# A change to a kernel

A Trainium2 kernel in raw Bass. Each change is traced through the code before it is run; then its result is given, and at the end why.

## The inputs

From the reference program:

~~~python
D_MODEL = 1024
BATCH = 1
SEQ = 128
DEPTH = 2
DEC_BATCH = 1
DEC_SEQ = 256
PAST_LEN = 128
GRID_W = 64
HEAD_DIM = 64
A_HEADS = 4
A_KV = 2
WINDOW = 128
B_HEADS = 4
B_KV = 2
Q_BLOCK = 128
ROPE_THETA = 10000.0
ROPE_QUARTER = HEAD_DIM // 4
SSM_HEADS = 8
SSM_HEAD_DIM = 64
D_SSM = SSM_HEADS * SSM_HEAD_DIM
SSM_GROUPS = 2
SSM_STATE = 64
CONV_W = 3
CHUNK = 128
XBC_DIM = D_SSM + 2 * SSM_GROUPS * SSM_STATE
D_MIX = A_HEADS * HEAD_DIM + B_HEADS * HEAD_DIM + D_SSM
IN_SIZES = (A_HEADS * HEAD_DIM, A_KV * HEAD_DIM, A_KV * HEAD_DIM,
            B_HEADS * HEAD_DIM, B_KV * HEAD_DIM, B_KV * HEAD_DIM,
            D_SSM, XBC_DIM, 2 * SSM_HEADS)
D_IN = (A_HEADS + 2 * A_KV + B_HEADS + 2 * B_KV) * HEAD_DIM + D_SSM + XBC_DIM + 2 * SSM_HEADS
N_EGROUPS = 4
EXPERTS_PER_GROUP = 4
N_EXPERTS = N_EGROUPS * EXPERTS_PER_GROUP
TOP_K_IN_GROUP = 2
D_EXPERT = 256
EPS = 1e-6
kernel_name = 'hymba_prefix_diffusion_step'
f32 = jnp.float32
~~~

The reference program's inputs, by name, type and shape:

~~~text
x_prompt: float32 [1, 128, 1024]
x_sample: float32 [1, 256, 1024]
cache_a_k: float32 [1, 2, 128, 2, 64]
cache_a_v: float32 [1, 2, 128, 2, 64]
cache_b_k: float32 [1, 2, 128, 2, 64]
cache_b_v: float32 [1, 2, 128, 2, 64]
state_ssm_fwd: float32 [1, 2, 8, 64, 64]
state_ssm_bwd: float32 [1, 2, 8, 64, 64]
c: float32 [1, 1024]
c_ctx: float32 [1024]
norm1_g: float32 [2, 1024]
norm2_g: float32 [2, 1024]
final_norm_g: float32 [1024]
w_ada: float32 [2, 1024, 6144]
b_ada: float32 [2, 6144]
w_in: float32 [2, 1024, 2320]
a_sink: float32 [2, 4]
q_norm_g: float32 [2, 64]
k_norm_g: float32 [2, 64]
conv_w: float32 [2, 3, 768]
conv_b: float32 [2, 768]
dt_bias: float32 [2, 2, 8]
a_log: float32 [2, 2, 8]
d_skip: float32 [2, 8]
ssm_norm_g: float32 [2, 512]
w_out: float32 [2, 1024, 1024]
w_router_group: float32 [2, 1024, 4]
b_router_group: float32 [2, 4]
w_router_expert: float32 [2, 1024, 16]
b_router_expert: float32 [2, 16]
w_gate: float32 [2, 16, 1024, 256]
w_up: float32 [2, 16, 1024, 256]
w_down: float32 [2, 16, 256, 1024]
~~~

## The kernel

This version passes the check below. Parts that the changes do not touch are left out, as marked.

~~~python
from contextlib import ExitStack
import numpy as np
import concourse.bass as bass
from concourse import mybir
from concourse.alu_op_type import AluOpType as ALU
ACT = mybir.ActivationFunctionType
F32 = mybir.dt.float32
F32R = mybir.dt.float32r
BF16 = mybir.dt.bfloat16
I32 = mybir.dt.int32
AX = mybir.AxisListType
P = 128
DEPTH, D, SEQ, DEC = 2, 1024, 128, 256
KD = D // P
TILES = (SEQ + DEC) // P
TOK = TILES * P
HD = 64
# ... lines 18 to 21 left out
OFF_B, OFF_Z, OFF_XBC, OFF_DT = 512, 1024, 1536, 2304
NG, EPG, FE = 4, 4, 256
NE = NG * EPG
# ... lines 25 to 27 left out
PIECE = 2048
RING = 8
HELD = 3
SPLITS = 3
# ... lines 32 to 34 left out
N_PROW = 92
T_DTB, T_AL, T_DSK, T_SINK, T_BG, T_BE, T_GQK = 0, 16, 32, 40, 44, 48, 64
# ... lines 37 to 46 stand in the diff
names = ["ident", "incl_f", "incl_b", "after", "before", "iota"]
C_AT = {n: P * i for i, n in enumerate(names)}
# ... lines 49 to 58 left out
    key = np.arange(DEC)[None, :]
# ... lines 60 to 71 left out
def columns(i):
    def col(v):
        return v.reshape(-1, P).T
    parts = []
    for l in range(DEPTH):
        parts += [col(i[n][l]) for n in ("norm1_g", "norm2_g", "b_ada", "conv_w", "conv_b", "ssm_norm_g")]
# ... lines 78 to 88 stand in the diff
    for l in range(DEPTH):
        for name, at in (("dt_bias", T_DTB), ("a_log", T_AL), ("d_skip", T_DSK), ("a_sink", T_SINK),
                         ("b_router_group", T_BG), ("b_router_expert", T_BE)):
            v = i[name][l].reshape(-1)
            tab[:, l, at:at + v.size] = v
# ... lines 94 to 100 stand in the diff
        for d, name in enumerate(("state_ssm_fwd", "state_ssm_bwd")):
            h0[:, l, d, :] = i[name][0, l].reshape(SG, 4, HD, 64).transpose(0, 3, 1, 2).reshape(P, 2 * P)
    t[:, AT_TAB:AT_WR], t[:, AT_WR:AT_CV] = tab.reshape(P, -1), wr.reshape(P, -1)
    t[:, AT_CV:AT_CK], t[:, AT_CK:AT_H0], t[:, AT_H0:] = cv.reshape(P, -1), ck.reshape(P, -1), h0.reshape(P, -1)
# ... lines 105 to 125 left out
UNITS = [u for e in range(NE + 1) for u in
         ([("gua", e), ("gub", e)] if e < NE else []) + ([("down", e - 1)] if e else [])]
UNIT_AT = {u: n for n, u in enumerate(UNITS)}
# ... lines 129 to 147 stand in the diff
def layer_steps(l):
    ada = [("ada", l, t, k) for t in (1, 2) for k in range(KD)]
    ahead = [("ada", l + 1, 0, k) for k in range(KD)] if l + 1 < DEPTH else []
# ... lines 151 to 157 left out
    at = heads.index(("scores", 2))
    heads[at:at] = [("ssm_off", 1)]
    at = heads.index(("scores", 3))
    heads[at:at] = [("ssm_off", 2)]
    at = heads.index(("scores", 4))
    heads[at:at] = [("wsplit", 0)]
    at = heads.index(("scores", 2))
# ... lines 165 to 167 left out
    for i, h in enumerate(heads):
        s.append(h)
        want = min(len(rest), len(rest) * (i + 1) * 3 // (len(heads) * 2)) if i < len(heads) // 3 else \
            len(rest) // 2 + (len(rest) - len(rest) // 2) * (i + 1 - len(heads) // 3) // (len(heads) - len(heads) // 3)
# ... lines 172 to 181 stand in the diff
    late = set()
    more_pieces = []
# ... lines 184 to 210 left out
        return key[0] in ("gua", "gub", "down")
# ... lines 212 to 216 left out
    for n, key in enumerate(pieces):
        if key in late:
# ... lines 219 to 230 left out
        for n, key in enumerate(more_pieces):
            key = (key[0], l, *key[1:])
            place[key], in_slot[key] = HELD + n % (RING - HELD), n // (RING - HELD) + 1
    with ExitStack() as ctx:
# ... lines 235 to 240 left out
        def counter():
            n = [0]
            def more():
# ... lines 244 to 247 left out
        with ExitStack() as shared:
            hT = sb("hT", [P, KD, TOK], c=shared)
# ... lines 250 to 254 left out
        pcol = sb("pcol", [P, N_PCOL])
        par = sb("par", [P, N_PARAMS])
        tab = par[:, AT_TAB:AT_WR].rearrange("p (l n) -> p l n", l=DEPTH)
        wr = par[:, AT_WR:AT_CV].rearrange("p (l k n) -> p l k n", l=DEPTH, k=KD)
# ... lines 259 to 274 left out
        flag = sb("flag", [P, DEPTH], I32)
# ... lines 276 to 320 left out
        with moe:
            splits.append(sb("split2", [P, 2, PIECE], F32R, c=moe))
            h_hi = sb("h_hi", [P, TILES, KD, P], F32R, c=moe)
            h_lo = sb("h_lo", [P, TILES, KD, P], F32R, c=moe)
            sel = sb("sel", [P, TILES, NG, P], F32R, c=moe)
            selT = sb("selT", [P, NG, TOK], F32R, c=moe)
            y_hi = sb("y_hi", [P, NG, D], F32R, c=moe)
# ... lines 328 to 334 stand in the diff
            rt = sb("rt", [P, 24, TILES, NG], c=moe)
# ... lines 336 to 342 stand in the diff
        ring_full = [sem(f"ring{b}_full") for b in range(RING)]
        pieces_used = sem("pieces_used")
        units_spent = sem("units_spent")
        out_spent = sem("out_spent")
        const_in, pcol_in, par_in = (sem(n) for n in ("const_in", "pcol_in", "par_in"))
        x_in = [sem(f"x_in{half}") for half in range(2)]
        dve_step, act_step, pool_step = (sem(n) for n in ("dve_step", "act_step", "pool_step"))
# ... lines 350 to 353 left out
        sig, per = {}, {}
        dve_steps, act_steps, pool_steps = counter(), counter(), counter()
# ... lines 356 to 366 left out
        more_sig = [{n: sem(f"more{l}_{n}") for n in ("sel", "sgl", "yhi", "whi", "wlo", "hthi", "sq", "fold")} for l in range(DEPTH)]
# ... lines 368 to 374 left out
        def more(key):
# ... lines 376 to 380 left out
        def fill(key, b=None):
            if b is None:
                turn[0] = (turn[0] + 1) % 7
                b = turn[0]
            n_reads, n_fills = (more_reads[key[1]], more_fills[key[1]]) if more(key) else (reads, fills)
            before = n_reads[b]
            n_reads[b] += 1
            n_fills[b] += 1
            uses[key], read_at[key] = (b, n_fills[b]), n_reads[b]
            return read_sem(key), before
# ... lines 391 to 394 left out
        def bank(key):
            return psum[:, uses[key][0], :]
        def filled(key):
            return full_sem(key), 1
        def full(key):
            return full_sem(key), uses[key][1]
        def was_read(key):
            return read_sem(key), 1
        def taken(key):
            return read_sem(key), read_at[key]
# ... lines 405 to 408 left out
        def modulated(l, n, c):
            at = 2 * l + n
            if at in (0, 2 * DEPTH):
                return sig["h"], (20 if at else 0) + c + 1
            return (sig["h_by_act"], 4 * (at - 1) + c // 2 + 1) if c % 2 else (sig["h"], KD + 4 * (at - 1) + c // 2 + 1)
# ... lines 414 to 440 left out
        def _(pe):
            ident = c_("ident")
            def ada(l, t, k):
# ... lines 444 to 448 left out
                for q in range(4):
                    last = pe.matmul(psum[32 * q:32 * q + 32, 7, :], silu_c[:, k, :], w[:, q * 512:(q + 1) * 512],
                                     start=(k == 0), stop=(k == KD - 1), skip_group_check=True,
                                     tile_position=(0, 32 * q))
# ... lines 453 to 457 left out
            def ada_turn(l, t):
# ... lines 459 to 476 left out
            def first(j):
# ... lines 478 to 480 left out
                pe.wait_ge(*fill(key, 7))
# ... lines 482 to 485 left out
                last.then_inc(*filled(key))
                used_with(key, key)
            def first_turn(j):
                pe.wait_ge(*taken(("first", 0, j)))
                key = ("firstT", 0, j)
                pe.wait_ge(*fill(key, 7))
                for i in range(2):
                    last = pe.matmul(psum[:, 7, 2 * i:2 * i + 2], ada_rows[:, i * P:(i + 1) * P], pcol[:, R_QUADS:R_QUADS + 2],
                                     start=True, stop=True, skip_group_check=True)
                last.then_inc(*filled(key))
            first(0)
            first_turn(0)
            first(1)
            def moe(l, kind, arg):
                if kind == "weights":
                    p = arg[0]
                    pe.wait_ge(sig["cw"], per["cw"] * l + 1)
                    pe.wait_ge(*fill(("cwT", l, p)))
                    dst = bank(("cwT", l, p))
                    for m in range(TILES):
                        last = pe.matmul(dst[0:2 * EPG, 0:NG * P], cw_parts[:, m, :, :].rearrange("p i j -> p (i j)"),
                                         sel[:, m, :, :].rearrange("p g s -> p (g s)"),
                                         start=(m == 0), stop=(m == TILES - 1))
                    last.then_inc(*filled(("cwT", l, p)))
                    for g in range(NG):
                        pe.wait_ge(*fill(("selT", l, p, g)))
                        dst = bank(("selT", l, p, g))
                        for m in range(TILES):
                            last = pe.transpose(dst[:, m * P:(m + 1) * P], sel[:, m, g, :].bitcast(F32), ident)
                        last.then_inc(*filled(("selT", l, p, g)))
                    pe.wait_ge(*taken(("cwT", l, p)))
                    pe.wait_ge(*fill(("cwg", l, p)))
                    dst = bank(("cwg", l, p))
                    for g in range(NG):
                        last = pe.matmul(dst[:, g * EPG:(g + 1) * EPG], cwT[:, g * P:(g + 1) * P],
                                         pcol[0:2 * EPG, R_PARTS:R_PARTS + EPG], start=True, stop=True)
                    last.then_inc(*filled(("cwg", l, p)))
# ... lines 523 to 538 stand in the diff
                        last.then_inc(*filled(("xg", l, p, t, i)))
                elif kind in ("gua", "gub"):
                    p, e = arg
                    g = e // EPG
                    half = 1 if kind == "gub" else 0
# ... lines 544 to 551 left out
                    if not half:
                        pe.wait_ge(*fill(("gu", l, p, e), 4 + e % 2))
# ... lines 554 to 612 left out
            for l in range(DEPTH):
                for step in STEPS[l]:
# ... lines 615 to 682 left out
                    elif kind == "turn_qk":
# ... lines 684 to 687 left out
                        for t in range(2):
                            pe.wait_ge(*fill(("qkT", l, m, t)))
                            dst = bank(("qkT", l, m, t))
                            for i in range(3):
                                at = t * OFF_B + i * P
# ... lines 693 to 779 left out
                    elif kind == "scores":
# ... lines 781 to 799 left out
                        if m:
                            for kv in range(NKV):
                                last = pe.matmul(dsts[kv][:, DEC:TOK], qkT[half[kv], 3 * t + i, m * P:(m + 1) * P],
                                                 ckT[half[kv], l, t, :], start=False, stop=True,
                                                 skip_group_check=True)
# ... lines 805 to 821 left out
                    elif kind == "values":
# ... lines 823 to 829 left out
                        for c in range(chunks):
                            for kv in range(NKV):
                                at = t * OFF_B + 384 + kv * HD
# ... lines 833 to 846 left out
                    elif kind == "wout":
                        for n, (half, part) in enumerate(OUT_UNITS):
# ... lines 849 to 857 left out
                            for c in range(4 * half, 4 * half + 4):
                                cols = slice((c % 4) * P, (c % 4 + 1) * P)
                                if part:
                                    pe.wait_ge(*fill(("wout", l, c)))
                                dst = bank(("wout", l, c))
                                for k in range(4):
                                    for i, (w, x) in enumerate(((hi, a_hi), (hi, a_lo), (lo, a_hi))):
                                        last = pe.matmul(dst[:, 0:TOK], w[:, k, cols], x[:, k, :],
                                                         start=(part == 1 and k == 0 and i == 0),
                                                         stop=(part == 0 and k == 3 and i == 2))
                                if not part:
                                    last.then_inc(*filled(("wout", l, c)))
# ... lines 870 to 900 stand in the diff
                        dst = bank(("rank", l))
                        every = TILES * NG
                        goh = rt[:, 0, :, :].rearrange("p m g -> p (m g)")
                        pe.matmul(dst[:, 0:every], c_("before"), goh, start=True, stop=False, skip_group_check=True)
# ... lines 905 to 908 left out
                        last.then_inc(*filled(("rank", l)))
                    elif kind == "flag":
                        pe.wait_ge(sig["flag"], l + 1)
# ... lines 912 to 926 left out
        def _(sp):
# ... lines 928 to 930 left out
            def load(key):
                dst = slot(key)
                kind, l, at = key[0], key[1], key[2:]
# ... lines 934 to 986 left out
        def _(act):
# ... lines 988 to 1025 left out
            def norm(l, n):
# ... lines 1027 to 1032 left out
                at = 2 * l + n
                if at in (0, 2 * DEPTH):
                    return
                for c in range(1, KD, 2):
                    if c < 4:
                        act.wait_ge(sig["hx"], 2 * at)
# ... lines 1039 to 1044 left out
            def moe(l, kind, arg):
                if kind == "weights":
                    p = arg[0]
                    if p:
                        act.wait_ge(*full(("sc", l, p - 1, KD - 1)))
                    key = ("cwT", l, p)
                    act.wait_ge(*full(key))
                    act.copy(cwT, bank(key)[0:2 * EPG, :]).then_inc(*was_read(key))
                    for g in range(NG):
                        key = ("selT", l, p, g)
                        act.wait_ge(*full(key))
# ... lines 1056 to 1067 stand in the diff
                    src = bank(("gu", l, p, e))
# ... lines 1069 to 1075 stand in the diff
                    if n >= SPLITS:
                        act.wait_ge(*done[unit_key(l, p, n - SPLITS)])
                    elif p:
                        act.wait_ge(*full(("sc", l, p - 1, KD - 1)))
                    elif n == 0:
                        act.wait_ge(*full(("hrow", l, TILES - 1, 1)))
                    act.copy(splits[n % SPLITS][:, 0, :], slot(key)).then_inc(raised("whi", l, p), 1)
                elif kind == "turn_hid":
# ... lines 1084 to 1087 left out
                    act.copy(hidT[:, e % 2, :], src[:, 0:2 * P]).then_inc(raised("hthi", l, p), 1)
# ... lines 1089 to 1099 left out
            for l in range(DEPTH):
                for step in STEPS[l]:
# ... lines 1102 to 1235 left out
                    elif kind == "gate_norm":
# ... lines 1237 to 1243 left out
                        act.activation(nrm[:, 27:30], nrm[:, 27:30], ACT.Exp, scale=-0.5).then_inc(sig["yrs"], 1)
# ... lines 1245 to 1251 left out
                    elif kind == "wsplit":
                        if arg[0]:
                            for b in range(len(BLOCKS)):
                                act.wait_ge(*taken(("values", l, b)))
                            act.copy(o_hi, oT).then_inc(sig["ohi"], 1)
                        out_hi(l, arg[0])
                    elif kind == "wout":
# ... lines 1259 to 1278 stand in the diff
                    elif kind == "more":
                        with act.If(over != 0):
                            for kind, *arg in more_steps():
                                moe(l, kind, arg)
                            for c in range(KD):
                                act.wait_ge(*taken(("sc", l, PASSES - 1, c)))
# ... lines 1285 to 1290 left out
        def _(dve):
            tt, ts, stt = dve.tensor_tensor, dve.tensor_scalar, dve.scalar_tensor_tensor
# ... lines 1293 to 1399 left out
            def first_of(out, eq, scratch, mi):
                iota4 = c_("iota", 4).unsqueeze(1).to_broadcast((P, TILES, 4))
                stt(scratch, eq, -100.0, iota4, ALU.mult, ALU.add).then_inc(dve_step, 1)
                dve.wait_ge(dve_step, dve_steps())
                dve.tensor_reduce(mi, scratch, AX.X, ALU.min).then_inc(dve_step, 1)
                dve.wait_ge(dve_step, dve_steps())
                return tt(out, scratch, mi.to_broadcast((P, TILES, 4)), ALU.is_equal)
            def select(l, p, slots):
# ... lines 1408 to 1410 left out
                ins.then_inc(raised("sel", l, p), 1)
            def moe(l, kind, arg):
                if kind == "select":
                    p = arg[0]
                    if p:
                        dve.wait_ge(*full(("cwg", l, p - 1)))
                        select(l, p, rt[:, 18 + p, :, :])
                elif kind == "weights":
                    key = ("cwg", l, arg[0])
                    dve.wait_ge(*full(key))
                    src = bank(key)
# ... lines 1422 to 1431 stand in the diff
                    if e >= 2:
                        dve.wait_ge(*full(("hidT", l, p, e - 2)))
# ... lines 1434 to 1440 stand in the diff
                    tt(lo, slot(unit_key(l, p, n)), hi.bitcast(F32), ALU.subtract).then_inc(raised("wlo", l, p), 1)
                elif kind == "turn_hid":
# ... lines 1443 to 1445 left out
                    tt(hidT_lo[:, e % 2, :], bank(key)[:, 0:2 * P], hidT[:, e % 2, :].bitcast(F32), ALU.subtract)\
                        .then_inc(*was_read(key))
                elif kind == "down":
                    p, e = arg
                    if e % EPG == EPG - 1:
                        g = e // EPG
                        for half in range(2):
                            key = ("yg", l, p, g, half)
                            part = slice(half * 512, (half + 1) * 512)
                            dve.wait_ge(raised("yhi", l, p), times("yhi", l, p, 2 * g + half + 1))
                            tt(y_lo[:, g, part], psum[:, uses[key][0], :],
                                             y_hi[:, g, part].bitcast(F32), ALU.subtract).then_inc(*was_read(key))
# ... lines 1458 to 1460 left out
            for l in range(DEPTH):
                for step in STEPS[l]:
# ... lines 1463 to 1472 left out
                            dve.tensor_copy(ident_b, c_("ident"))
                            dve.tensor_copy(sides[:, 0, :], c_("after"))
                            dve.tensor_copy(sides[:, 1, :], c_("before"))
# ... lines 1476 to 1549 left out
                    elif kind == "ssm_in":
# ... lines 1551 to 1570 left out
                        for g in range(2):
                            key = ("bg1" if g else "bg", l, m)
                            src = both[g]
                            part = cbw[:, 4 * g:4 * g + 4, :]
# ... lines 1575 to 1585 left out
                    elif kind == "ssm_y":
# ... lines 1587 to 1592 left out
                        if m:
# ... lines 1594 to 1596 left out
                            for g in range(2):
                                part = slice(64 * g, 64 * g + 64)
# ... lines 1599 to 1672 left out
                    elif kind == "turn_mix":
                        for c in range(4, KD):
# ... lines 1675 to 1678 left out
                            stt(m_lo[:, c - 4, :], bank(key)[:, 0:TOK], g, m_hi[:, c - 4, :].bitcast(F32),
                                ALU.mult, ALU.subtract).then_inc(*was_read(key))
# ... lines 1681 to 1684 left out
                    elif kind == "gate_scale":
                        dve.wait_ge(sig["yrs"], per["yrs"] * l + 1)
                        for m in range(TILES):
                            ins = ts(y[:, m, :], y[:, m, :], nrm[:, 27 + m:28 + m], None, ALU.mult)
                        ins.then_inc(sig["yn"], 1)
                    elif kind == "wout":
                        out_lo(l, 2)
                        for c in range(KD):
# ... lines 1693 to 1699 stand in the diff
                        n = NG + NE
                        bias = tab[:, l, T_BG:T_BG + n].unsqueeze(1).to_broadcast((P, TILES, n))
                        tt(lg, src[:, 0:TILES * n].rearrange("p (m n) -> p m n", n=n), bias, ALU.add).then_inc(*was_read(key))
                        dve.wait_ge(*taken(key))
                        col = lambda i, j: rt[:, i, :, j:j + 1]
# ... lines 1705 to 1714 stand in the diff
                                rt[:, 0, :, :].unsqueeze(3).to_broadcast((P, TILES, NG, EPG)), ALU.mult).then_inc(dve_step, 1)
# ... lines 1716 to 1724 stand in the diff
                        dve.wait_ge(dve_step, dve_steps())
                        first_of(rt[:, 11, :, :], rt[:, 8, :, :], rt[:, 9, :, :], col(6, 3)).then_inc(dve_step, 1)
                        dve.wait_ge(dve_step, dve_steps())
                        stt(rt[:, 12, :, :], rt[:, 11, :, :], -BIG, rt[:, 10, :, :], ALU.mult, ALU.add).then_inc(dve_step, 1)
                        dve.wait_ge(dve_step, dve_steps())
                        dve.tensor_reduce(col(13, 0), rt[:, 12, :, :], AX.X, ALU.max).then_inc(dve_step, 1)
                        dve.wait_ge(dve_step, dve_steps())
                        tt(col(3, 0), col(13, 0), col(6, 2), ALU.subtract).then_inc(sig["ed0"], 1)
                        tt(rt[:, 8, :, :], rt[:, 12, :, :], bc(col(13, 0)), ALU.is_equal).then_inc(dve_step, 1)
                        dve.wait_ge(dve_step, dve_steps())
                        first_of(rt[:, 14, :, :], rt[:, 8, :, :], rt[:, 9, :, :], col(13, 1)).then_inc(dve_step, 1)
                        dve.wait_ge(dve_step, dve_steps())
                        dve.wait_ge(sig["ge"], per["ge"] * l + 1)
                        dve.tensor_reduce(col(13, 2), rt[:, 2, :, :], AX.X, ALU.add).then_inc(dve_step, 1)
                        dve.wait_ge(dve_step, dve_steps())
                        dve.wait_ge(sig["ed"], per["ed"] * l + 1)
                        stt(col(15, 0), col(3, 0), 1.0, col(13, 2), ALU.add, ALU.mult).then_inc(dve_step, 1)
                        dve.wait_ge(dve_step, dve_steps())
                        dve.reciprocal(col(15, 1), col(15, 0)).then_inc(dve_step, 1)
                        dve.wait_ge(dve_step, dve_steps())
                        tt(col(15, 2), col(15, 1), col(3, 0), ALU.mult).then_inc(dve_step, 1)
                        dve.wait_ge(dve_step, dve_steps())
                        tt(rt[:, 16, :, :], rt[:, 11, :, :], bc(col(15, 1)), ALU.mult)
                        tt(rt[:, 17, :, :], rt[:, 14, :, :], bc(col(15, 2)), ALU.mult).then_inc(dve_step, 1)
                        dve.wait_ge(dve_step, dve_steps())
                        tt(rt[:, 1, :, :], rt[:, 16, :, :], rt[:, 17, :, :], ALU.add).then_inc(dve_step, 1)
                        dve.wait_ge(dve_step, dve_steps())
                        dve.tensor_copy(cw_parts[:, :, 0, :], rt[:, 1, :, :]).then_inc(dve_step, 1)
# ... lines 1753 to 1769 stand in the diff
                        every = TILES * NG
                        src = bank(key)
                        stt(rt[:, 4, :, :], src[:, 0:every].rearrange("p (m g) -> p m g", g=NG), 1.0, rt[:, 0, :, :],
                            ALU.add, ALU.mult).then_inc(dve_step, 1)
                        dve.wait_ge(dve_step, dve_steps())
# ... lines 1775 to 1788 stand in the diff
                        with dve.If(over != 0):
                            for kind, *arg in more_steps():
                                moe(l, kind, arg)
                            dve.wait_ge(more_sig[l]["sq"], KD - 2)
                            for c in range(1, KD - 2):
                                if c > 1:
                                    dve.wait_ge(more_sig[l]["fold"], c - 1)
                                tt(sq[:, 0, :], sq[:, 0, :], sq[:, c, :], ALU.add).then_inc(more_sig[l]["fold"], 1)
# ... lines 1797 to 1800 left out
        def _(pool):
            tt = pool.tensor_tensor
            pool.wait_ge(const_in, 16)
            pool.wait_ge(par_in, 16)
            for l in range(DEPTH):
                for step in STEPS[l]:
# ... lines 1807 to 1825 left out
                    tt(yx.rearrange("p (h n) -> p h n", h=SH), xh,
                                    skip[:, m, :].unsqueeze(2).to_broadcast((P, SH, HD)), ALU.mult).then_inc(sig["yx"], 1)
# ... lines 1828 to 1834 left out
def kernel(**inputs):
    import concourse.bacc as bacc
    from concourse.bass_utils import run_bass_kernel_spmd as run
    nc = bacc.Bacc("TRN2", target_bir_lowering=False, num_devices=1)
# ... lines 1839 to 1846 stand in the diff
    arrays["par"] = parameters(host)
    x = np.concatenate([host["x_prompt"][0], host["x_sample"][0]], 0)
    arrays["xT"] = np.ascontiguousarray(x.T.reshape(KD, P, TOK).transpose(1, 0, 2))
    w = arrays["w_out"].copy()
# ... lines 1851 to 1860 left out
~~~

## The check

Each version is built for the chip and then run in the instruction-level simulator with its race detector on. The run must end, and the outputs must be finite and agree with the reference within bounds. A version can fail by a data race, a semaphore race, a deadlock, NaN or inf, wrong values, a read of memory that it has not written, or a refusal by the build. The simulator fills memory that was never written with NaN and refuses most reads of bytes that still belong to an earlier tile. The race detector takes semaphore waits and drains, with what follows from them, as order. Queue order serves between TensorE's matmuls and transposes, except in the row-tile case below; on another engine it does not order a compute instruction's write after an earlier compute instruction's read, whatever the distance. It also counts as data races, when nothing orders them, two engines on one PSUM bank and 32-partition quadrant, reads included; two matmuls from different row tiles of one tiling mode into one bank and quadrant; and two Pool instructions in which different Q7 cores both read or both write the same 16 partitions, the cores being counted from each operand's start partition. A wait on an engine's compute instruction covers its earlier compute instructions. Most reads of SBUF or PSUM bytes last written under another tensor's name are refused, padding included.

## Change 1, to the kernel above

~~~diff
--- before.py
+++ after.py
@@ -37,10 +37,11 @@
 N_TAB = T_GQK + 6 * HD
 R_QUADS = 2 * N_PROW + 24
 R_PARTS = R_QUADS + 2
-N_PCOL = R_PARTS + EPG
+R_ADD = R_PARTS + EPG
+N_PCOL = R_ADD + NG + NE
 AT_TAB = 0
 AT_WR = AT_TAB + DEPTH * N_TAB
-AT_CV = AT_WR + DEPTH * KD * 20
+AT_CV = AT_WR + DEPTH * KD * 32
 AT_CK = AT_CV + DEPTH * 2 * 128
 AT_H0 = AT_CK + DEPTH * 2 * 128
 N_PARAMS = AT_H0 + DEPTH * 2 * 256
@@ -78,11 +79,12 @@
     parts += [col(i["final_norm_g"]), col(i["c_ctx"]), col(i["c"][0])]
     parts.append((np.arange(P)[:, None] % 32 == np.arange(2)[None, :]).astype(np.float32))
     parts.append((np.arange(P)[:, None] % EPG == np.arange(EPG)[None, :]).astype(np.float32))
+    parts.append((np.arange(P)[:, None] % 32 == np.arange(NG + NE)[None, :]).astype(np.float32))
     return np.ascontiguousarray(np.concatenate(parts, 1))
 def parameters(i):
     t = np.zeros((P, N_PARAMS), np.float32)
     tab = t[:, AT_TAB:AT_WR].reshape(P, DEPTH, N_TAB)
-    wr = t[:, AT_WR:AT_CV].reshape(P, DEPTH, KD, NG + NE)
+    wr = t[:, AT_WR:AT_CV].reshape(P, DEPTH, KD, 32)
     cv = t[:, AT_CV:AT_CK].reshape(P, DEPTH, 2, P)
     ck = t[:, AT_CK:AT_H0].reshape(P, DEPTH, 2, P)
     h0 = t[:, AT_H0:].reshape(P, DEPTH, 2, 2 * P)
@@ -94,7 +96,7 @@
         for j in range(6):
             tab[:, l, T_GQK + j * HD:T_GQK + (j + 1) * HD] = i["q_norm_g" if j < NH else "k_norm_g"][l]
         wr[:, l, :, 0:NG] = i["w_router_group"][l].reshape(KD, P, NG).transpose(1, 0, 2)
-        wr[:, l, :, NG:] = i["w_router_expert"][l].reshape(KD, P, NE).transpose(1, 0, 2)
+        wr[:, l, :, NG:NG + NE] = i["w_router_expert"][l].reshape(KD, P, NE).transpose(1, 0, 2)
         for n, name in enumerate(("cache_a", "cache_b")):
             cv[:, l, n, :] = i[name + "_v"][0, l].reshape(P, NKV * HD)
             ck[:, l, n, :] = i[name + "_k"][0, l].reshape(P, NKV * HD).T
@@ -129,19 +131,22 @@
 GATHERS = [(t, 0) for t in range(KD // 2)] + [x for t in range(KD // 2) for x in ((t, 1), (t + KD // 2, 0))] + \
     [(t, 1) for t in range(KD // 2, KD)]
 def moe_steps(p):
-    s = [("select", p), ("split", p, 0), ("gather", p), ("split", p, 1), ("weights", p), ("split", p, 2)]
-    def unit(kind, e):
-        n = UNIT_AT[kind, e] + SPLITS
-        return [("split", p, n)] if n < len(UNITS) else []
-    for e in range(NE + 1):
+    def split(n):
+        return [("split_hi", p, n), ("split_lo", p, n)] if n < len(UNITS) else []
+    def behind(kind, e):
+        return split(UNIT_AT[kind, e] + SPLITS)
+    once = p == 0
+    s = [("select", p)] + split(0) + [("gather", p, 0)] + split(1) + [("gather", p, 1)] + split(2)
+    s += [("gua", p, 0), ("split_hi", p, 3)] + [("combine",)] * once + [("split_lo", p, 3), ("gub", p, 0), ("split_hi", p, 4)]
+    s += [("gua", p, 1), ("weights", p)] + [("flag",)] * once + [("hid", p, 0), ("split_lo", p, 4), ("turn_hid", p, 0)]
+    s += behind("gua", 1) + [("gub", p, 1), ("hid", p, 1)] + behind("gub", 1) + [("down", p, 0)] + behind("down", 0)
+    for e in range(2, NE + 1):
         if e < NE:
             s.append(("gua", p, e))
-        if e:
-            s.append(("turn_hid", p, e - 1))
+        s.append(("turn_hid", p, e - 1))
         if e < NE:
-            s += unit("gua", e) + [("gub", p, e)] + unit("gub", e)
-        if e:
-            s += [("down", p, e - 1)] + unit("down", e - 1)
+            s += behind("gua", e) + [("gub", p, e), ("hid", p, e)] + behind("gub", e)
+        s += [("down", p, e - 1)] + behind("down", e - 1)
     return s + [("scatter", p)]
 def more_steps():
     return [s for p in range(1, TILES) for s in moe_steps(p)]
@@ -172,10 +177,15 @@
         s += rest[done:want]
         done = want
     s += [("turn_mix",)] + ada[14:] + [("ada_turn", l, 2), ("wsplit", 1), ("wout",), ("norm", 1)] + ahead[:3]
-    s += [("router",), ("hrow", 0), ("rank",), ("hrow", 1), ("hrow", 2), ("h_lo",)] + ahead[3:] + [("flag",)]
+    s += [("router", 0)] + [("hrow", m, 0) for m in range(TILES)] + ahead[3:5] + [("router", 1), ("hrow", 0, 1), ("logits",)]
+    s += [("h_hi", 0, 0), ("h_hi", 1, 0), ("h_hi", 2, 0), ("h_hi", 0, 1), ("h_lo", 0, 0), ("rank",)] + ahead[5:]
+    s += [("hrow", 1, 1), ("hrow", 2, 1), ("h_hi", 1, 1), ("h_hi", 2, 1), ("h_lo", 1, 0), ("h_lo", 2, 0)]
+    s += [("h_lo", m, 1) for m in range(TILES)]
+    experts = moe_steps(0)
     if ahead:
-        s.append(("ada_turn", l + 1, 0))
-    return s + [("combine",)] + moe_steps(0) + [("more",)]
+        at = experts.index(("gather", 0, 1)) + 1
+        experts[at:at] = [("ada_turn", l + 1, 0)]
+    return s + experts + [("more",)]
 def build(nc, a, a_out):
     PASSES = TILES
     pieces = []
@@ -328,7 +338,7 @@
             y_lo = sb("y_lo", [P, NG, D], F32R, c=moe)
             xg = [y.rearrange("p g (t s) -> p g t s", t=KD) for y in (y_hi, y_lo)]
             sg = sb("sg", [P, 2, FE], c=moe)
-            lgT = sg.rearrange("p b f -> p (b f)")[0:NG + NE, 0:TOK]
+            lgT = sg.rearrange("p b f -> p (b f)")[:, 0:TOK]
             hid = sb("hid", [P, 2, FE], c=moe)
             hidT = sb("hidT", [P, 2, FE], F32R, c=moe)
             lg = sb("lg", [P, TILES, NG + NE], c=moe)
@@ -336,7 +346,7 @@
             e16 = sb("e16", [P, TILES, NE], c=moe)
             cwg = sb("cwg", [P, NG, EPG], c=moe)
             cw_parts = sb("cw_parts", [P, TILES, 2, EPG], F32R, c=moe)
-            cwT = sg.rearrange("p b f -> p (b f)")[0:2 * EPG, :]
+            cwT = hid.rearrange("p b f -> p (b f)")[0:2 * EPG, :]
         psum = ctx.enter_context(nc.psum_tensor("psum", [P, 8, 512], F32))[:]
         bank_full = [sem(f"bank{b}_full") for b in range(8)]
         bank_read = [sem(f"bank{b}_read") for b in range(8)]
@@ -523,16 +533,16 @@
                 elif kind == "gather":
                     p = arg[0]
                     pe.wait_ge(raised("sel", l, p), times("sel", l, p, 1))
-                    for t, i in GATHERS:
+                    for t, i in GATHERS if arg[1] == 0 else []:
                         src = (h_hi, h_lo)[i]
                         pe.wait_ge(*fill(("xg", l, p, t, i)))
                         dst = bank(("xg", l, p, t, i))
                         for m in range(TILES):
-                            if t == 0 and i == 0:
-                                pe.wait_ge(sig["hhi"], per["hhi"] * l + 2 * m + 2)
-                            elif t == 0:
-                                pe.wait_ge(*taken(("hrow", l, m, 0)))
-                                pe.wait_ge(*taken(("hrow", l, m, 1)))
+                            half, first_use = t // 4, t % 4 == 0
+                            if first_use and i == 0:
+                                pe.wait_ge(sig["hhi"], per["hhi"] * l + TILES * half + m + 1)
+                            elif first_use:
+                                pe.wait_ge(*taken(("hrow", l, m, half)))
                             last = pe.matmul(dst[:, 0:NG * P], src[:, m, t, :],
                                              sel[:, m, :, :].rearrange("p g s -> p (g s)"),
                                              start=(m == 0), stop=(m == TILES - 1))
@@ -870,31 +880,34 @@
                             if part:
                                 last.then_inc(out_spent, 1)
                     elif kind == "router":
+                        r = arg[0]
+                        if r == 0:
+                            pe.wait_ge(par_in, 16)
+                            pe.wait_ge(*fill(("logitsT", l)))
+                        dst = bank(("logitsT", l))
+                        for q in range(4):
+                            k = 4 * r + q
+                            pe.wait_ge(*modulated(l, 1, k))
+                            last = pe.matmul(dst[32 * q:32 * q + 32, 0:TOK], wr[:, l, k, :], hT[:, k, :], start=(r == 0),
+                                             stop=(r == 1), skip_group_check=True, tile_position=(0, 32 * q))
+                        if r:
+                            last.then_inc(*filled(("logitsT", l)))
+                    elif kind == "logits":
                         n = NG + NE
-                        pe.wait_ge(par_in, 16)
-                        pe.wait_ge(*fill(("logitsT", l)))
-                        dst = bank(("logitsT", l))
-                        for k in range(KD):
-                            pe.wait_ge(*modulated(l, 1, k))
-                            last = pe.matmul(dst[0:n, 0:TOK], wr[:, l, k, :], hT[:, k, :],
-                                             start=(k == 0), stop=(k == KD - 1))
-                        last.then_inc(*filled(("logitsT", l)))
                         pe.wait_ge(*taken(("logitsT", l)))
                         pe.wait_ge(*fill(("logits", l)))
                         dst = bank(("logits", l))
                         for m in range(TILES):
-                            last = pe.transpose(dst[:, m * n:(m + 1) * n], lgT[:, m * P:(m + 1) * P],
-                                                ident[0:n, 0:n])
+                            last = pe.matmul(dst[:, m * n:(m + 1) * n], lgT[:, m * P:(m + 1) * P], pcol[:, R_ADD:R_ADD + n],
+                                             start=True, stop=True, skip_group_check=True)
                         last.then_inc(*filled(("logits", l)))
                     elif kind == "hrow":
-                        m = arg[0]
-                        for half in range(2):
-                            pe.wait_ge(*fill(("hrow", l, m, half)))
-                            dst = bank(("hrow", l, m, half))
-                            for j in range(4):
-                                last = pe.transpose(dst[:, j * P:(j + 1) * P],
-                                                    hT[:, 4 * half + j, m * P:(m + 1) * P], ident)
-                            last.then_inc(*filled(("hrow", l, m, half)))
+                        m, half = arg
+                        pe.wait_ge(*fill(("hrow", l, m, half)))
+                        dst = bank(("hrow", l, m, half))
+                        for j in range(4):
+                            last = pe.transpose(dst[:, j * P:(j + 1) * P], hT[:, 4 * half + j, m * P:(m + 1) * P], ident)
+                        last.then_inc(*filled(("hrow", l, m, half)))
                     elif kind == "rank":
                         pe.wait_ge(sig["goh"], per["goh"] * l + 1)
                         pe.wait_ge(*fill(("rank", l)))
@@ -1056,12 +1069,9 @@
                         src = bank(key)
                         act.copy(selT[:, g, :], src[:, 0:TOK]).then_inc(*was_read(key))
                 elif kind == "gather":
-                    p = arg[0]
-                    for t in range(KD):
+                    p, half = arg
+                    for t in range(4 * half, 4 * half + 4):
                         gathered(act, act.copy, l, p, t, 0)
-                        if p == 0 and t == KD // 2 - 1:
-                            act.wait_ge(sig["ed0"], per["ed0"] * l + 1)
-                            act.activation(rt[:, 3, :, 0:1], rt[:, 3, :, 0:1], ACT.Exp).then_inc(sig["ed"], 1)
                 elif kind == "gub":
                     p, e = arg
                     act.wait_ge(*full(("gu", l, p, e)))
@@ -1069,7 +1079,7 @@
                     if e >= 2:
                         act.wait_ge(*taken(("gu", l, p, e - 2)))
                     act.activation(sg[:, e % 2, :], src[:, 0:FE], ACT.Silu).then_inc(raised("sgl", l, p), 1)
-                elif kind == "split":
+                elif kind == "split_hi":
                     p, n = arg
                     key = unit_key(l, p, n)
                     act.wait_ge(*landed(key))
@@ -1259,20 +1269,21 @@
                         out_hi(l, 2)
                         squares(l, 1, range(0, 3))
                         out_hi(l, 3)
-                    elif kind == "router":
+                    elif kind == "logits":
                         key = ("logitsT", l)
                         act.wait_ge(*full(key))
-                        src = bank(key)
-                        act.copy(lgT, src[0:NG + NE, 0:TOK]).then_inc(*was_read(key))
-                        act.wait_ge(sig["ge0"], per["ge0"] * l + 1)
-                        act.activation(rt[:, 2, :, :], rt[:, 2, :, :], ACT.Exp).then_inc(sig["ge"], 1)
-                    elif kind == "hrow":
-                        m = arg[0]
-                        for half in range(2):
-                            act.wait_ge(*full(("hrow", l, m, half)))
-                            src = bank(("hrow", l, m, half)).rearrange("p (a t) -> p a t", t=8)
-                            dst = h_hi[:, m, :, 64 * half:64 * half + 64].rearrange("p t a -> p a t")
-                            act.copy(dst, src).then_inc(sig["hhi"], 1)
+                        act.copy(lgT, bank(key)[:, 0:TOK]).then_inc(*was_read(key))
+                    elif kind == "h_hi":
+                        m, half = arg
+                        act.wait_ge(*full(("hrow", l, m, half)))
+                        src = bank(("hrow", l, m, half)).rearrange("p (t s) -> p t s", t=4)
+                        act.copy(h_hi[:, m, 4 * half:4 * half + 4, :], src).then_inc(sig["hhi"], 1)
+                        if (m, half) == (0, 1):
+                            act.wait_ge(sig["ge0"], per["ge0"] * l + 1)
+                            act.activation(rt[:, 2, :, :], rt[:, 2, :, :], ACT.Exp).then_inc(sig["ge"], 1)
+                    elif kind == "combine":
+                        act.wait_ge(sig["ed0"], per["ed0"] * l + 1)
+                        act.activation(rt[:, 3, :, 0:1], rt[:, 3, :, 0:1], ACT.Exp).then_inc(sig["ed"], 1)
                     elif kind == "flag":
                         act.wait_ge(sig["flag"], l + 1)
                         over = act.value_load(flag[0:1, l:l + 1], min_val=0, max_val=1)
@@ -1422,10 +1433,10 @@
                     dve.tensor_copy(cwg.rearrange("p g j -> p (g j)"), src[:, 0:NE]).then_inc(*was_read(key))
                     dve.wait_ge(*taken(key))
                 elif kind == "gather":
-                    p = arg[0]
-                    for t in range(KD):
+                    p, half = arg
+                    for t in range(4 * half, 4 * half + 4):
                         gathered(dve, dve.tensor_copy, l, p, t, 1)
-                elif kind == "gub":
+                elif kind == "hid":
                     p, e = arg
                     key = ("gu", l, p, e)
                     dve.wait_ge(raised("sgl", l, p), times("sgl", l, p, e + 1))
@@ -1434,7 +1445,7 @@
                     src = psum[:, uses[key][0], :]
                     stt(hid[:, e % 2, :], sg[:, e % 2, :], cwg[:, e // EPG, e % EPG:e % EPG + 1],
                                       src[:, FE:2 * FE], ALU.mult, ALU.mult).then_inc(*was_read(key))
-                elif kind == "split":
+                elif kind == "split_lo":
                     p, n = arg
                     dve.wait_ge(raised("whi", l, p), times("whi", l, p, n + 1))
                     hi, lo = splits[n % SPLITS][:, 0, :], splits[n % SPLITS][:, 1, :]
@@ -1693,7 +1704,7 @@
                             if c == 4:
                                 out_lo(l, 3)
                             residual(("wout", l, c), c, l, G1)
-                    elif kind == "router":
+                    elif kind == "logits":
                         key = ("logits", l)
                         dve.wait_ge(*full(key))
                         src = bank(key)
@@ -1705,10 +1716,14 @@
                         bc = lambda v: v.to_broadcast((P, TILES, 4))
                         dve.tensor_reduce(col(6, 0), lg[:, :, 0:NG], AX.X, ALU.max).then_inc(dve_step, 1)
                         dve.wait_ge(dve_step, dve_steps())
+                        tt(rt[:, 8, :, :], lg[:, :, 0:NG], bc(col(6, 0)), ALU.is_equal).then_inc(dve_step, 1)
+                        dve.wait_ge(dve_step, dve_steps())
+                        first_of(rt[:, 0, :, :], rt[:, 8, :, :], rt[:, 9, :, :], col(6, 1)).then_inc(sig["goh"], 1)
                         tt(rt[:, 2, :, :], lg[:, :, 0:NG], bc(col(6, 0)), ALU.subtract).then_inc(sig["ge0"], 1)
-                        tt(rt[:, 8, :, :], lg[:, :, 0:NG], bc(col(6, 0)), ALU.is_equal).then_inc(dve_step, 1)
-                        dve.wait_ge(dve_step, dve_steps())
-                        first_of(rt[:, 0, :, :], rt[:, 8, :, :], rt[:, 9, :, :], col(6, 1)).then_inc(sig["goh"], 1)
+                    elif kind == "combine":
+                        n = NG + NE
+                        col = lambda i, j: rt[:, i, :, j:j + 1]
+                        bc = lambda v: v.to_broadcast((P, TILES, 4))
                         dve.wait_ge(sig["goh"], per["goh"] * l + 1)
                         tt(e16.rearrange("p m (g j) -> p m g j", g=NG),
                                 lg[:, :, NG:n].rearrange("p m (g j) -> p m g j", g=NG),
@@ -1716,9 +1731,6 @@
                         dve.wait_ge(dve_step, dve_steps())
                         dve.tensor_reduce(rt[:, 10, :, :], e16.rearrange("p m (g j) -> p m j g", g=NG), AX.X, ALU.add).then_inc(dve_step, 1)
                         dve.wait_ge(dve_step, dve_steps())
-                    elif kind == "combine":
-                        col = lambda i, j: rt[:, i, :, j:j + 1]
-                        bc = lambda v: v.to_broadcast((P, TILES, 4))
                         dve.tensor_reduce(col(6, 2), rt[:, 10, :, :], AX.X, ALU.max).then_inc(dve_step, 1)
                         dve.wait_ge(dve_step, dve_steps())
                         tt(rt[:, 8, :, :], rt[:, 10, :, :], bc(col(6, 2)), ALU.is_equal).then_inc(dve_step, 1)
@@ -1753,17 +1765,22 @@
                         dve.wait_ge(dve_step, dve_steps())
                         tt(cw_parts[:, :, 1, :], rt[:, 1, :, :], cw_parts[:, :, 0, :].bitcast(F32), ALU.subtract)\
                             .then_inc(sig["cw"], 1)
+                        dve.wait_ge(*taken(("rank", l)))
+                        dve.tensor_reduce(rt[:, 5, 1, 0:1], rt[:, 5, 0, :], AX.X, ALU.max).then_inc(dve_step, 1)
+                        dve.wait_ge(dve_step, dve_steps())
+                        ts(flag[:, l:l + 1], rt[:, 5, 1, 0:1], float(P), None, ALU.is_gt).then_inc(sig["flag"], 1)
+                        for p in range(1, PASSES):
+                            ins = ts(rt[:, 18 + p, :, :], rt[:, 4, :, :], -float(P * p), None, ALU.add)
+                        ins.then_inc(dve_step, 1)
+                        dve.wait_ge(dve_step, dve_steps())
                     elif kind == "h_lo":
-                        for m in range(TILES):
-                            for half in range(2):
-                                key = ("hrow", l, m, half)
-                                dve.wait_ge(sig["hhi"], per["hhi"] * l + 2 * m + half + 1)
-                                dve.wait_ge(*full(key))
-                                src = bank(key).rearrange("p (a t) -> p a t", t=8)
-                                part = slice(64 * half, 64 * half + 64)
-                                tt(h_lo[:, m, :, part].rearrange("p t a -> p a t"), src,
-                                                 h_hi[:, m, :, part].bitcast(F32).rearrange("p t a -> p a t"),
-                                                 ALU.subtract).then_inc(*was_read(key))
+                        m, half = arg
+                        key = ("hrow", l, m, half)
+                        dve.wait_ge(sig["hhi"], per["hhi"] * l + TILES * half + m + 1)
+                        dve.wait_ge(*full(key))
+                        part = slice(4 * half, 4 * half + 4)
+                        tt(h_lo[:, m, part, :], bank(key).rearrange("p (t s) -> p t s", t=4), h_hi[:, m, part, :].bitcast(F32),
+                           ALU.subtract).then_inc(*was_read(key))
                     elif kind == "rank":
                         key = ("rank", l)
                         dve.wait_ge(*full(key))
@@ -1775,14 +1792,6 @@
                         select(l, 0, rt[:, 4, :, :])
                         dve.tensor_reduce(rt[:, 5, 0, :], src[:, every:2 * every].rearrange("p (m g) -> p g m", g=NG),
                                           AX.X, ALU.add).then_inc(*was_read(key))
-                        dve.wait_ge(*taken(key))
-                        dve.tensor_reduce(rt[:, 5, 1, 0:1], rt[:, 5, 0, :], AX.X, ALU.max).then_inc(dve_step, 1)
-                        dve.wait_ge(dve_step, dve_steps())
-                        ts(flag[:, l:l + 1], rt[:, 5, 1, 0:1], float(P), None, ALU.is_gt).then_inc(sig["flag"], 1)
-                        for p in range(1, PASSES):
-                            ins = ts(rt[:, 18 + p, :, :], rt[:, 4, :, :], -float(P * p), None, ALU.add)
-                        ins.then_inc(dve_step, 1)
-                        dve.wait_ge(dve_step, dve_steps())
                     elif kind == "more":
                         dve.wait_ge(sig["flag"], l + 1)
                         over = dve.value_load(flag[0:1, l:l + 1], min_val=0, max_val=1)
@@ -1839,8 +1848,8 @@
     host = {n: np.asarray(v) for n, v in inputs.items()}
     arrays = {n: np.ascontiguousarray(host[n]) for n in _WEIGHTS}
     arrays["const"] = constants()
-    arrays["w_gu"] = np.ascontiguousarray(np.stack([host[n].reshape(DEPTH, NE, P, 2, 4, FE) for n in ("w_gate", "w_up")], 5)
-                                          .transpose(0, 1, 3, 2, 4, 5, 6).reshape(DEPTH, NE, 2, P, PIECE))
+    arrays["w_gu"] = np.ascontiguousarray(np.stack([host[n].reshape(DEPTH, NE, 2, 4, P, FE) for n in ("w_gate", "w_up")], 5)
+                                          .transpose(0, 1, 2, 4, 3, 5, 6).reshape(DEPTH, NE, 2, P, PIECE))
     arrays["pcol"] = columns(host)
     arrays["first"] = np.ascontiguousarray(host["w_ada"][0, :, 0:2 * D].reshape(KD, P, 2, KD, P).transpose(3, 1, 0, 2, 4)
                                            .reshape(KD, P, PIECE))
~~~

### Trace

1. Hunks in order.
 - R_ADD and N_PCOL widen `pcol` by 20 columns; `wr` is padded from 20 to 32 columns per k.
 - `columns` and `parameters` fill these.
 - `moe_steps` is reordered: split becomes split_hi/split_lo, gather is halved, "hid" is separated from "gub", and "weights" moves behind gua 0, gub 0 and gua 1, with "combine" and "flag" in between.
 - `layer_steps` splits router, hrow, h_hi and h_lo.
 - `lgT` takes all 128 partitions of `sg`; `cwT` moves from `sg` to `hid`.
 - PE: gather waits, router in four column tiles, logits by matmul, hrow per half.
 - ACT: gather halves, split_hi, logits, h_hi, combine.
 - DVE: gather halves, hid, split_lo, logits/combine, flag arithmetic moved, h_lo per half.
 - Host: the `w_gu` layout changes.

2. Router. For r=0, q=0..3, k=q goes to partitions 32q..32q+31 with start=True; for r=1, k=4+q goes to the same place with stop. Does one start clear another's bits? The Trainium skill's PSUM page says the zero region is the bank times the quadrants written, so the four groups are independent. All use row tile 0 with K=128, hence no row-tile conflict. `wr` columns 20..31 come from `np.zeros`, so all 128 partitions of the bank's 384 columns are written before `act.copy(lgT, bank(key)[:, 0:TOK])`.

3. Logits. Output = sum over p of lgT[p, token] * (p%32 == n), n in 0..19, which adds the four quadrants. Three matmuls with start=True use columns 0:20, 20:40 and 40:60; later starts clear bits but not data, and nothing accumulates. The values hold. `pcol` is already used on PE by `first_turn`.

4. Feature order. `h_hi[:, m, 4*half + j, :]` now holds feature (4*half+j)*128 + p, from hT chunk 4*half+j. `w_gu` reshaped to (2, 4, P, FE) gives half*512 + j*128 + p, the same index. The signal `hhi` is raised in the order (0,0),(1,0),(2,0),(0,1),(1,1),(2,1); the waits `TILES * half + m + 1` give 1,2,3,4,5,6. These match.

5. Banks through the router phase. Let logitsT take b. Then hrow(0..2,0) take b+1..b+3, hrow(0,1) takes b+4, logits b+5, rank b+6 (mod 7). hrow(1,1) takes b, released by ACT's lgT copy. hrow(2,1) takes b+1 and waits for h_lo(0,0), which on DVE stands before "rank" and needs only hhi 1. No cycle is seen here.

6. `cwT` in `hid`. ACT writes it in "weights"; PE reads it for cwg; DVE "weights" waits `full(("cwg", l, p))` before `hid` overwrites it. PE's `turn_hid` of earlier experts precedes the cwT matmul on PE. As far as ordering goes, the alias is covered.

7. Now the new step order around "weights", for p=0: gua 0, split_hi 3, combine, split_lo 3, gub 0, split_hi 4, gua 1, weights, flag, hid 0, split_lo 4, turn_hid 0, ..., gub 1, hid 1. Which banks are held when PE reaches "weights"?
 - gua with e=0: `pe.wait_ge(*fill(("gu", l, p, e), 4 + e % 2))` claims bank 4.
 - gua with e=1 claims bank 5.
 - Each `fill` does `n_reads[b] += 1`, so the next fill of that bank waits until that fill's own read has been counted.
 - The read of ("gu", l, 0, 0) is counted by the DVE's `stt(hid[:, e % 2, :], ...).then_inc(*was_read(key))` under kind "hid". ACT's Silu under "gub" increments only `raised("sgl", l, p)`.

8. What does PE "weights" claim? The block is printed in full and unchanged: `fill(("cwT", l, p))`, four times `fill(("selT", l, p, g))`, then `fill(("cwg", l, p))`, none with an explicit bank. Each steps `turn[0] = (turn[0] + 1) % 7`. These are six consecutive banks out of 0..6, so exactly one bank is skipped.
 - If the skipped bank is 4, bank 5 is among the six.
 - If the skipped bank is 5, bank 4 is among them.
 - Otherwise both are.
 So for any starting value of `turn`, at least one of the six fills lands on bank 4 or 5.

9. Can that fill's wait be met? Question: does any read of gu 0 or gu 1 precede cwg?
 - Case bank 4: PE waits for the read of gu(0), made by DVE "hid" 0. On the DVE queue "weights" stands before "hid" 0, and it begins `key = ("cwg", l, arg[0])`, `dve.wait_ge(*full(key))`. Full cwg is raised by the last matmul of PE "weights", which is behind the blocked fill (or is the blocked fill itself when cwg lands there). That is a closed cycle: PE waits for DVE hid 0, DVE waits for cwg, cwg waits on PE.
 - Case bank 5: the fill waits for the read of gu(1), made by DVE "hid" 1. That is behind DVE "weights" too, and gub 1, which completes the gu(1) accumulation, is behind "weights" on PE. The same cycle closes.
 Only TensorE's weight load may be pulled ahead; the Trainium skill's tensor page keeps matmuls in program order, and a PE queue stopped at a semaphore wait does not reach cwg.

10. Could the earlier order have escaped for a reason still present? In the old list ("weights", p) stood before every ("gua", ...), so banks 4 and 5 had no unread gu fill of that pass, and DVE reached cwg before any gu read was needed. The new order removes that. A hidden override of `turn` inside the six fills is not possible, since lines from `p = arg[0]` to the cwg increment are printed without gaps. Is `more` a way out through separate counters? cwT and gu carry the same l and p, so they use the same `reads` array for the pass.

11. Remaining places, briefly. In DVE "combine", `rt[:, 3]`, ACT's `ed` and the PE's `cw` wait are ordered: ACT combine waits ed0 and DVE waits `per["ed"] * l + 1`. The flag arithmetic waits `taken(("rank", l))`, covering `rt[:, 5, 0]`. `h_hi(0,1)` waits ge0, raised by DVE logits, which needs only the logits bank, filled earlier on PE. None of these closes a cycle or leaves an access open. The size growth is 768 bytes plus 80 per partition; the total cannot be formed.

12. Weighing. The cycle of steps 8 and 9 is met in layer 0, pass 0, on every schedule and with any bank rotation. No earlier race or refusal was found in the printed lines. The forecast is a deadlock among PE, ACT and DVE at the "weights" step: PE is stuck on a `bank_read` wait for bank 4 or 5, and DVE is stuck on full cwg (or earlier behind it).

Verdict before the run: it deadlocks (chance of passing: 4 in 100).

### Result

The version deadlocked.

~~~text
DeadlockException: Deadlock detected!
simulate(): machine quiescent with 30 timeline(s) still parked — deadlock:
  core 0 I-12052: parked on SemWait { wait: SyncWait { sync_type: semaphore, id: 100, ant_name: Some("bank0_full"), wait_mode: sem_ge_imm, wait_value: Some(21), wait_reg: None }, receive_overhead_ns: 7 }
  core 0 I-1394: parked on SemWait { wait: SyncWait { sync_type: semaphore, id: 112, ant_name: Some("bank4_read"), wait_mode: sem_ge_imm, wait_value: Some(21), wait_reg: None }, receive_overhead_ns: 29 }
  core 0 I-14168: parked on SemWait { wait: SyncWait { sync_type: semaphore, id: 161, ant_name: Some("da_lo"), wait_mode: sem_ge_imm, wait_value: Some(2), wait_reg: None }, receive_overhead_ns: 35 }
[cut]
~~~

## Trying a fix

Steps 7 to 9 found this fault. PE's `bank4_read` wait for 21 is their bank 4 case; `bank0_full` at 21 is likely DVE's wait for cwg; the list is cut. Behind gua 0 and gua 1, whose unread fills hold banks 4 and 5, the six fills must avoid these banks; moving all of "weights" would undo the reordering.

~~~diff
--- before.py
+++ after.py
@@ -393,4 +393,8 @@
                 turn[0] = (turn[0] + 1) % 7
                 b = turn[0]
+            if key[0] in ("cwT", "cwg"):
+                b = 0
+            elif key[0] == "selT":
+                b = (1, 2, 3, 6)[key[3]]
             n_reads, n_fills = (more_reads[key[1]], more_fills[key[1]]) if more(key) else (reads, fills)
             before = n_reads[b]
~~~

The six fills now use 0, 1, 2, 3, 6 and 0 again, and PE already waits for the cwT read before cwg. Earlier xg readers precede "weights" on ACT and DVE, so no wait reaches the unread gu banks. The rotation still advances six times, which leaves later bank choices as they were. The left-out hidT and down fills, and faults behind the deadlock, are the remaining risk; passing is likelier than not. Chance of passing: 80 in 100.

The patched version passed the check.

The run confirms that no deadlock is left in the check once the six fills keep off banks 4 and 5; the patched version was not run on a chip. The patch cures the fault. It keeps the new step order and gives up only the free rotation of these fills. The second fill of bank 0 waits for the cwT read, which PE awaits anyway. Banks passed at the six `fill` calls are another place to mend (not run); `turn` would then not advance there, so later bank choices would change.

## Why change 1 failed

A fill may wait only for a read that its engine reaches without needing that fill or anything behind it. The rule follows from `fill`, which makes each claim of a bank wait for the reads of all earlier claims. Before change 1 the same rotating fills were safe, because "weights" came before every "gua" of its pass. A chip would hang too (not run): these are real semaphore waits, and the tensor page keeps matmuls in program order.

The trace in hindsight. The forecast was right. Steps 8 and 9 decided it, and they hold. The result points to the bank 4 case of step 9. Step 1 slips on the order: "flag" does not stand between the gu steps and "weights" but directly after "weights", as step 7 lists it. Step 5's bank rotation depends partly on left-out lines of the "ada" block, and step 10's claim of the same `reads` array for both keys depends on the left-out body of `more(key)`; the cycle in pass 0 matches the message either way. Step 11 named no second fault, and the patched version showed none in the check.

To carry over. When a step that takes rotating PSUM banks is moved behind fills of fixed banks, list which banks its fills can reach, and check that the read freeing each one does not need, directly or through an earlier wait on its engine, the fill that waits for it or anything that the filling engine issues after that fill.
